# A change to a kernel

A Trainium2 kernel in Tile for eight cores. Each change is traced through the code before it is run; then its result is given, and at the end why.

## The inputs

From the reference program:

~~~python
D_MODEL = 1024
BATCH = 1
SEQ = 512
DEPTH = 1
D_PLE = 256
N_ATTN_HEADS = 8
HEAD_DIM = 64
D_ATTN = N_ATTN_HEADS * HEAD_DIM
N_GMLP_GROUPS = 8
GMLP_GROUP_DIM = 64
D_GMLP = N_GMLP_GROUPS * GMLP_GROUP_DIM
D_MIX = D_ATTN + D_GMLP
D_IN_PROJ = 3 * D_ATTN + 2 * D_GMLP
D_FF = 4 * D_MODEL
MOBA_BLOCK = 256
MOBA_TOPK = 3
Q_CHUNK = 128
GMLP_CHUNK = 128
ROPE_THETA = 500000.0
ROPE_DIM = HEAD_DIM // 4
NORM_EPS = 1e-6
NEG_INF = -1e30
kernel_name = "hymba_moba_gmlp_hybrid_layer"
_drawn_inputs = setup_float32
def setup_float32(seed: int = 0) -> dict:
    key = jax.random.key(0)
    ks = jax.random.split(key, 20)
    f32 = jnp.float32
    def nrm(k, shape, scale):
        return jax.random.normal(k, shape, f32) * scale
    def gain(k, shape):
        return 1.0 + 0.05 * jax.random.normal(k, shape, f32)
    return {
        "x": jax.random.normal(ks[0], (BATCH, SEQ, D_MODEL), f32),
        "p": jax.random.normal(ks[1], (DEPTH, BATCH, SEQ, D_PLE), f32),
        "mix_pre_g": gain(ks[2], (DEPTH, D_MODEL)),
        "w_in": nrm(ks[3], (DEPTH, D_MODEL, D_IN_PROJ), D_MODEL ** -0.5),
        "gmlp_ln_g": gain(ks[4], (DEPTH, D_GMLP)),
        "gmlp_ln_b": nrm(ks[5], (DEPTH, D_GMLP), 0.02),
        "w_s": nrm(ks[6], (DEPTH, N_GMLP_GROUPS, GMLP_CHUNK, GMLP_CHUNK), GMLP_CHUNK ** -0.5),
        "b_s": 1.0 + 0.1 * jax.random.normal(ks[7], (DEPTH, N_GMLP_GROUPS, GMLP_CHUNK), f32),
        "attn_out_g": gain(ks[8], (DEPTH, D_ATTN)),
        "gmlp_out_g": gain(ks[9], (DEPTH, D_GMLP)),
        "w_o": nrm(ks[10], (DEPTH, D_MIX, D_MODEL), D_MIX ** -0.5),
        "mix_post_g": gain(ks[11], (DEPTH, D_MODEL)),
        "mlp_pre_g": gain(ks[12], (DEPTH, D_MODEL)),
        "w_up": nrm(ks[13], (DEPTH, D_MODEL, D_FF), D_MODEL ** -0.5),
        "w_down": nrm(ks[14], (DEPTH, D_FF, D_MODEL), D_FF ** -0.5),
        "mlp_post_g": gain(ks[15], (DEPTH, D_MODEL)),
        "w_ple": nrm(ks[16], (DEPTH, D_PLE, D_MODEL), D_PLE ** -0.5),
        "w_ple_gate": nrm(ks[17], (DEPTH, D_MODEL, D_MODEL), D_MODEL ** -0.5),
        "b_ple_gate": nrm(ks[18], (DEPTH, D_MODEL), 0.02),
        "ple_post_g": gain(ks[19], (DEPTH, D_MODEL)),
    }
def setup_float32(seed=0):
    import zlib
    import numpy as np
    out = dict(_drawn_inputs(seed))
    spreads = {}
    factors = {}
    for name, (base, spread) in spreads.items():
        noise = np.random.default_rng([zlib.crc32(name.encode()), seed]).standard_normal(out[name].shape)
        drawn = base * np.exp(spread * noise) if base else spread * noise
        out[name] = __import__('jax').numpy.asarray(drawn.astype(out[name].dtype))
    for name, factor in factors.items():
        out[name] = (out[name] * factor).astype(out[name].dtype)
    return out
def setup_inputs():
    return {k: jnp.asarray(v).astype(jnp.bfloat16) for k, v in setup_float32(0).items()}
~~~

## The kernel

This version passes the check below.

~~~python
import numpy as np
import ml_dtypes
from concourse import mybir
import concourse.bass as bass
F32 = mybir.dt.float32
BF = mybir.dt.bfloat16
AF = mybir.ActivationFunctionType
ALU = mybir.AluOpType
AX = mybir.AxisListType
W8 = ("core_a", "core_b", "hbm")
G8 = [list(range(8))]
EPS = 1e-6
NEG = -1e30
def input_shard_spec():
    return {
        "gmlp_ln_g": (None, W8),
        "gmlp_ln_b": (None, W8),
        "w_s": (None, W8, None, None),
        "b_s": (None, W8, None),
        "w_up": (None, None, W8),
        "w_down": (None, W8, None),
    }
def _tables():
    pos = np.arange(512, dtype=np.float32)
    half = 8
    inv = np.float32(500000.0) ** (-np.arange(half, dtype=np.float32) / np.float32(half))
    ang = pos[:, None] * inv[None, :].astype(np.float32)
    cos, sin = np.cos(ang), np.sin(ang)
    c16 = np.concatenate([cos, cos], 1).reshape(4, 128, 16).transpose(1, 0, 2)
    s16 = np.concatenate([-sin, sin], 1).reshape(4, 128, 16).transpose(1, 0, 2)
    i = np.arange(128)
    quad = (i[:, None] % 32 == i[None, :] % 32).astype(np.float32)
    f32 = np.concatenate([c16.reshape(128, 64), s16.reshape(128, 64), quad], 1).astype(np.float32)
    ident = np.eye(128, dtype=np.float32)
    cmask = np.where(i[None, :] <= i[:, None], 0.0, NEG).astype(np.float32)
    tril_t = (i[:, None] <= i[None, :]).astype(np.float32)
    sel = np.zeros((128, 2, 32), np.float32)
    for r in range(8):
        for k in range(16):
            for m in range(2):
                sel[r * 16 + k, m, m * 16 + k] = 1
    ind = np.zeros((128, 2), np.float32)
    ind[:64, 0] = 1
    ind[64:, 1] = 1
    ones = np.zeros((128, 64), np.float32)
    ones[0] = 1
    qind = np.zeros((128, 128), np.float32)
    for q in range(4):
        qind[q, q * 32:(q + 1) * 32] = 1
    b16 = np.concatenate([cmask, tril_t, sel.reshape(128, 64), ones, ind, qind], 1).astype(ml_dtypes.bfloat16)
    return f32, b16, ident.astype(ml_dtypes.bfloat16)
def kernel(tc, ins, outs):
    nc = tc.nc
    out = outs[0]
    V, S, P, T, SP = nc.vector, nc.scalar, nc.gpsimd, nc.tensor, nc.sync
    f32np, b16np, idnp = _tables()
    f32d = nc.inline_tensor(f32np, name="tab_f32")
    b16d = nc.inline_tensor(b16np, name="tab_b16")
    idd = nc.inline_tensor(idnp, name="tab_id")
    E = mybir.EngineType
    with tc.sbuf_pool(name="sb", bufs=1) as sb, tc.psum_pool(name="ps", bufs=1) as psp:
        def st(shape, dt, name, bufs=1):
            return sb.tile(shape, dt, name=name, bufs=bufs)
        def pa(shape=(128, 512), dt=F32):
            return psp.tile(list(shape), dt, name="pa", tag="pa", bufs=4)
        def pt(shape, dt=BF):
            return psp.tile(list(shape), dt, name="pt", tag="pt", bufs=2)
        def pm(shape, dt=F32):
            return psp.tile(list(shape), dt, name="pm", tag="pm", bufs=1)
        def po(shape, dt=F32):
            return psp.tile(list(shape), dt, name="po", tag="po", bufs=1)
        xs = [st([128, 1024], BF, f"x{c}") for c in range(4)]
        win = st([128, 8, 5, 64], BF, "win")
        ident_t = st([128, 128], BF, "ident")
        cb = st([128, 514], BF, "cb")
        cf = st([128, 256], F32, "cf")
        gst = st([32, 128], BF, "gst")
        ws = st([128, 128], BF, "ws")
        lng = st([128, 64], BF, "lng")
        lnb = st([128, 64], BF, "lnb")
        bsr = st([1, 128], BF, "bsr")
        G4 = st([4, 4, 256], BF, "G4")
        xr = st([64, 1024], BF, "xr")
        psb = st([64, 256], BF, "psb")
        wo = st([128, 8, 1024], BF, "wo")
        wup = st([128, 8, 512], BF, "wup")
        wdn = st([128, 4, 1024], BF, "wdn")
        wple = st([128, 2, 1024], BF, "wple")
        wgt = st([128, 8, 1024], BF, "wgt")
        def load_x(eng, c):
            eng.dma_start(out=xs[c][:], in_=ins["x"][0, c * 128:(c + 1) * 128, :])
        S.dma_start(out=ident_t[:], in_=idd[:])
        load_x(SP, 0)
        load_x(S, 1)
        P.dma_start(out=gst[0:8, :], in_=ins["mix_pre_g"][0].rearrange("(k p) -> k p", p=128))
        pid_s = SP.partition_id()
        pid_a = S.partition_id()
        w5 = ins["w_in"][0].rearrange("(kt p) (b h d) -> p kt b h d", p=128, b=5, h=8)
        for kt in range(8):
            eng, pid = (SP, pid_s) if kt % 2 == 0 else (S, pid_a)
            eng.dma_start(out=win[:, kt],
                          in_=w5[:, kt, :, bass.ds(pid, 1), :].rearrange("p b o d -> p b (o d)"))
        S.preload_act_table(AF.Gelu)
        SP.dma_start(out=cf[:], in_=f32d[:])
        load_x(SP, 2)
        SP.dma_start(out=cb[:], in_=b16d[:])
        SP.dma_start(out=ws[:], in_=ins["w_s"][0, 0])
        load_x(SP, 3)
        P.dma_start(out=lnb[:], in_=ins["gmlp_ln_b"][0:1, :].broadcast_to([128, 64]))
        P.dma_start(out=bsr[:], in_=ins["b_s"][0, 0:1, :])
        P.dma_start(out=lng[:], in_=ins["gmlp_ln_g"][0:1, :].broadcast_to([128, 64]))
        P.dma_start(out=gst[16:24, 0:64], in_=ins["attn_out_g"][0].rearrange("(k p) -> k p", p=64))
        P.dma_start(out=gst[16:24, 64:128], in_=ins["gmlp_out_g"][0].rearrange("(k p) -> k p", p=64))
        P.dma_start(out=gst[24:32, :], in_=ins["mlp_post_g"][0].rearrange("(k p) -> k p", p=128))
        P.dma_start(out=gst[8:16, :], in_=ins["mlp_pre_g"][0].rearrange("(k p) -> k p", p=128))
        for j, nm_ in enumerate(("mix_post_g", "mlp_post_g", "ple_post_g", "b_ple_gate")):
            P.dma_start(out=G4[:, j, :], in_=ins[nm_][0].rearrange("(q f) -> q f", q=4))
        wov = ins["w_o"][0].rearrange("(b r d) n -> b d r n", b=2, d=64)
        def load_wo(b, r):
            SP.dma_start(out=wo[b * 64:(b + 1) * 64, r:r + 2, :], in_=wov[b, :, r:r + 2, :])
        def load_wo2(r):
            V.memset(wo[:, r:r + 2, 0:1], 0.0)
            load_wo(0, r)
            load_wo(1, r)
        def load_xr():
            V.memset(xr[:, 0:1], 0.0)
            for i in range(2):
                SP.dma_start(out=xr[i * 32:(i + 1) * 32, :], in_=ins["x"][0, bass.ds(pid_s * 32 + i * 256, 32), :])
        wupv = ins["w_up"][0].rearrange("(k p) n -> p k n", p=128)
        wdnv = ins["w_down"][0].rearrange("(k p) n -> p k n", p=128)
        wgtv = ins["w_ple_gate"][0].rearrange("(k p) n -> p k n", p=128)
        def load_wup(k):
            V.memset(wup[:, k:k + 2, 0:1], 0.0)
            SP.dma_start(out=wup[:, k:k + 2, :], in_=wupv[:, k:k + 2, :])
        def load_wdn(f):
            V.memset(wdn[:, f, 0:1], 0.0)
            SP.dma_start(out=wdn[:, f, :], in_=wdnv[:, f, :])
        def load_psb():
            for i in range(2):
                SP.dma_start(out=psb[i * 32:(i + 1) * 32, :], in_=ins["p"][0, 0, bass.ds(pid_s * 32 + i * 256, 32), :])
        def load_ple():
            V.memset(wple[:, :, 0:1], 0.0)
            for k in range(2):
                SP.dma_start(out=wple[:, k, :], in_=ins["w_ple"][0, k * 128:(k + 1) * 128, :])
        def load_wgt(k):
            V.memset(wgt[:, k, 0:1], 0.0)
            SP.dma_start(out=wgt[:, k, :], in_=wgtv[:, k, :])
        wz = st([128, 512], BF, "wz")
        V.memset(wz[:], 0.5)
        ident = ident_t[:]
        cmask = cb[:, 0:128]
        trilt = cb[:, 128:256]
        sel = cb[:, 256:320].rearrange("p (m c) -> p m c", m=2)
        ones1 = cb[0:1, 320:384]
        ind = cb[:, 384:386]
        qind = cb[0:4, 386:514]
        C16 = cf[:, 0:64].rearrange("p (c o d) -> p c o d", c=4, o=1)
        S16 = cf[:, 64:128].rearrange("p (c o d) -> p c o d", c=4, o=1)
        quad = cf[:, 128:256]
        nhalf = st([128, 4], F32, "nhalf")
        V.memset(nhalf[:], -0.5)
        H = range(2)
        st_src = [st([128, 2, 6], F32, f"st_src{i}") for i in H]
        st_all = [st([128, 8, 2, 6], F32, f"st_all{i}") for i in H]
        mixT = [st([128, 256], BF, f"mixT{i}") for i in H]
        mixA = [st([128, 8, 32], BF, f"mixA{i}") for i in H]
        hTm = [st([128, 8, 32], BF, f"hTm{i}") for i in H]
        hTa = [st([128, 8, 8, 32], BF, f"hTa{i}") for i in H]
        part = [st([128, 1024], BF, f"part{m}") for m in range(4)]
        pall = [st([128, 1024], BF, f"pall{m}") for m in range(4)]
        ob = [st([128, 256], BF, f"ob{i}") for i in H]
        oall = [st([128, 8, 256], BF, f"oall{i}") for i in H]
        opieces = {0: ((0, 128),), 1: tuple((q * 32, q * 32 + 32) for q in range(4))}
        so = [t[:] for t in st_all + mixA + hTa + pall] + [oall[i][a:b] for i in H for a, b in opieces[i]]
        with tc.collective(replica_groups=G8, shared_outs=so, sems=len(so)) as cc, \
                tc.manual_schedule(engines={E.PE, E.DVE, E.Activation}):
            sem_it = iter(cc.sems)
            def bcast(dst, src, **kw):
                sm = next(sem_it)
                inc = cc.remote_dma_broadcast_einops(dst, src, remote_sem=sm, **kw)
                return sm, inc
            def warm(n, wp=None):
                if wp is None:
                    wp = pa()[:]
                for _ in range(n):
                    T.matmul(wp, lhsT=wz[:, 0:wp.shape[0]], rhs=wz[:, 0:wp.shape[1]], start=True, stop=True)
            def v2(name, w=1, dt=F32):
                return [st([128, w], dt, f"{name}{i}") for i in H]
            ssx = v2("ssx", 2)
            ms = v2("ms", 2)
            rx = v2("rx", 2)
            A = [st([128, 2, 320], BF, f"A{i}") for i in H]
            qkT = [st([64, 2, 256], BF, f"qkT{i}") for i in H]
            uT = [st([128, 256], BF, f"uT{i}") for i in H]
            xT = [st([128, 8, 128], BF, f"xT{c}") for c in range(4)]
            gT = st([128, 32], F32, "gT")
            pj = {}
            tpx = {}
            def x_sq(c, eng):
                jk = st([128, 1024], BF, "jk", bufs=2)
                acc = ssx[c // 2][:, c % 2:c % 2 + 1]
                if eng is S:
                    S.activation(jk[:], xs[c][:], AF.Square, accum_out=acc)
                else:
                    eng.scalar_tensor_tensor(jk[:], xs[c][:], 1.0, xs[c][:], ALU.mult, ALU.mult, accum_out=acc)
            def x_tr(c):
                tpx[c] = pt([128, 8, 128]) if c < 2 else pa([128, 8, 128], BF)
                for k in range(8):
                    T.transpose(tpx[c][:, k, :], xs[c][:, k * 128:(k + 1) * 128], ident)
            def x_cp(c, a=0, b=8):
                V.tensor_tensor(xT[c][:, a:b, :], tpx[c][:, a:b, :],
                                gT[:, a:b].rearrange("p (k o) -> p k o", o=1).broadcast_to([128, b - a, 128]), ALU.mult)
            def x_r(i):
                V.tensor_scalar(ms[i][:], ssx[i][:], 1.0 / 1024, EPS, ALU.mult, ALU.add)
                P.tensor_tensor(rx[i][:], ms[i][:], nhalf[:, 0:2], ALU.pow)
            def proj(ks, cs):
                for k in ks:
                    for c in cs:
                        T.matmul(pj[c][:], lhsT=xT[c][:, k, :], rhs=win[:, k].rearrange("p b d -> p (b d)"),
                                 start=(k == 0), stop=(k == 7))
            def evac(c):
                V.tensor_scalar(A[c // 2][:, c % 2, 0:192], pj[c][:, 0:192], rx[c // 2][:, c % 2:c % 2 + 1], None, ALU.mult)
            def gelu(c):
                S.activation(A[c // 2][:, c % 2, 192:320], pj[c][:, 192:320], AF.Gelu, scale=rx[c // 2][:, c % 2:c % 2 + 1])
            def rope(i):
                qk = A[i][:, :, 0:128].rearrange("p c (b d) -> p c b d", b=2)
                t1 = st([128, 2, 2, 16], F32, "t1", bufs=2)
                t2 = st([128, 2, 2, 16], F32, "t2", bufs=2)
                cs = slice(2 * i, 2 * i + 2)
                V.tensor_tensor(t1[:], qk[:, :, :, 0:16], C16[:, cs].broadcast_to([128, 2, 2, 16]), ALU.mult)
                V.tensor_tensor(t2[:, :, :, 0:8], qk[:, :, :, 8:16], S16[:, cs, :, 0:8].broadcast_to([128, 2, 2, 8]), ALU.mult)
                V.tensor_tensor(t2[:, :, :, 8:16], qk[:, :, :, 0:8], S16[:, cs, :, 8:16].broadcast_to([128, 2, 2, 8]), ALU.mult)
                V.tensor_tensor(qk[:, :, :, 0:16], t1[:], t2[:], ALU.add)
            def stats(i):
                for j in H:
                    V.bn_stats(st_src[i][:, j, :], A[i][:, j, 256:320])
                sm, inc = bcast(st_all[i][:].rearrange("p r c s -> p r (c s)"), st_src[i][:].rearrange("p c s -> p (c s)"),
                                repeat="R p f -> S p R f")
                cc.wait_inc(sm, inc, acquire=[st_all[i][:]])
            def qk_tr(i):
                qps = pt([64, 2, 2, 128])
                for j in H:
                    for b in H:
                        T.transpose(qps[:, b, j, :], A[i][:, j, b * 64:(b + 1) * 64], ident)
                V.tensor_scalar(qkT[i][:, 0, :], qps[:, 0].rearrange("p j d -> p (j d)"), 0.125, None, ALU.mult)
                V.tensor_copy(qkT[i][:, 1, :], qps[:, 1].rearrange("p j d -> p (j d)"))
            for i in H:
                V.memset(uT[i][0:64, :], 1.0)
            def u_tr(i):
                ups = pt([128, 2, 128])
                for j in H:
                    T.transpose(ups[64:128, j, :], A[i][:, j, 192:256], ident)
                S.copy(uT[i][64:128, :], ups[64:128].rearrange("p j d -> p (j d)"))
            sps = {}
            def scores(c):
                sp = sps[c] = pa()
                qT = qkT[c // 2][:, 0, (c % 2) * 128:(c % 2 + 1) * 128]
                lo = 0
                if c >= 2:
                    T.matmul(sp[:, 0:256], lhsT=qT, rhs=qkT[0][:, 1, :], start=True, stop=False)
                    lo = 256
                n = (c + 1) * 128
                T.matmul(sp[:, lo:n], lhsT=qT, rhs=qkT[c // 2][:, 1, 0:n - lo], start=(c < 2), stop=False)
                T.matmul(sp[:, c * 128:n], lhsT=ident, rhs=cmask, start=False, stop=True)
            prs = [st([128, 512], BF, f"pr{c}") for c in range(4)]
            pTs = [st([128, 4, 128], BF, f"pT{c}") for c in range(4)]
            nms = [st([128, 1], F32, f"nms{c}") for c in range(4)]
            rss = [st([128, 1], F32, f"rss{c}") for c in range(4)]
            ris = [st([128, 1], F32, f"ris{c}") for c in range(4)]
            def mx(c):
                V.tensor_reduce(nms[c][:], sps[c][:, 0:(c + 1) * 128], AX.X, ALU.max, negate=True)
            def ex(c):
                n = (c + 1) * 128
                S.activation(prs[c][:, 0:n], sps[c][:, 0:n], AF.Exp, bias=nms[c][:, 0:1], accum_out=rss[c][:])
            def psc(c, eng):
                n = (c + 1) * 128
                V.reciprocal(ris[c][:], rss[c][:])
                eng.tensor_scalar(prs[c][:, 0:n], prs[c][:, 0:n], ris[c][:, 0:1], None, ALU.mult)
            def ptr(c, cp):
                pps = pt([128, 4, 128])
                for k in range(c + 1):
                    T.transpose(pps[:, k, :], prs[c][:, k * 128:(k + 1) * 128], ident)
                cp(pTs[c][:, 0:c + 1, :], pps[:, 0:c + 1, :])
            psM = {}
            wsT = st([128, 128], BF, "wsT")
            def ws_prep():
                wsT_ps = pt([128, 128])
                T.transpose(wsT_ps[:], ws[:], ident)
                V.tensor_tensor(wsT[:], wsT_ps[:], trilt, ALU.mult)
            def g_bias(i):
                psM[i] = po([128, 256])
                w2 = wsT[:].rearrange("p (o t) -> p o t", o=1).broadcast_to([128, 2, 128])
                b2 = bsr[:].rearrange("p (o t) -> p o t", o=1).broadcast_to([1, 2, 128])
                T.matmul(psM[i][64:128, :], lhsT=lnb[:], rhs=w2, start=True, stop=False)
                T.matmul(psM[i][64:128, :], lhsT=ones1, rhs=b2, start=False, stop=False)
            def pv(c):
                j = c % 2
                for k in range(c + 1):
                    T.matmul(psM[c // 2][0:64, j * 128:(j + 1) * 128], lhsT=A[k // 2][:, k % 2, 128:192], rhs=pTs[c][:, k, :], start=(k == 0), stop=(k == c))
            mv = [st([128, 2, 2], F32, f"mv{i}") for i in H]
            lv, rl = v2("lv", 2), v2("rl", 2)
            vn = [st([128, 2, 64], BF, f"vn{i}") for i in H]
            vg = [st([128, 2, 64], BF, f"vg{i}") for i in H]
            def aggr(i):
                for j in H:
                    V.bn_aggr(mv[i][:, j, :], st_all[i][:, :, j, :])
                V.tensor_scalar(lv[i][:], mv[i][:, :, 1], EPS, None, ALU.add)
                P.tensor_tensor(rl[i][:], lv[i][:], nhalf[:, 0:2], ALU.pow)
            def ln_apply(i):
                for j in H:
                    V.tensor_scalar(vn[i][:, j, :], A[i][:, j, 256:320], mv[i][:, j, 0:1], rl[i][:, j:j + 1], ALU.subtract, ALU.mult)
                V.tensor_tensor(vg[i][:], vn[i][:], lng[:].rearrange("p (o d) -> p o d", o=1).broadcast_to([128, 2, 64]), ALU.mult)
            def g_mm(i):
                for j in H:
                    T.matmul(psM[i][64:128, j * 128:(j + 1) * 128], lhsT=vg[i][:, j, :], rhs=wsT[:], start=False, stop=(j == 1))
            def mix_out(i):
                V.tensor_tensor(mixT[i][:], psM[i][:], uT[i][:], ALU.mult)
                sm, inc = bcast(mixA[i][:], mixT[i][:].rearrange("p (s f) -> p s f", s=8), rearrange="R p S f -> S p R f")
                cc.wait_inc(sm, inc, acquire=[mixA[i][:]])
            grow = [st([128, 256], F32, f"grow{j}") for j in range(3)]
            xmy = v2("xmy", 256)
            def gains():
                gT_ps2 = pt([128, 32])
                T.transpose(gT_ps2[:], gst[:], ident[0:32, 0:32])
                V.tensor_copy(gT[:, 8:32], gT_ps2[:, 8:32])
            def rows(j):
                if j < 3:
                    gp = pa([128, 256])
                    T.matmul(gp[:], lhsT=qind, rhs=G4[:, j, :], start=True, stop=True)
                    S.copy(grow[j][:], gp[:])
                else:
                    i = j - 3
                    xp = pa([128, 256])
                    for q in range(4):
                        T.matmul(xp[q * 32:(q + 1) * 32, :], lhsT=ident[0:64, i * 32:(i + 1) * 32], rhs=xr[:, q * 256:(q + 1) * 256],
                                 start=True, stop=True)
                    S.copy(xmy[i][:], xp[:])
            mixG = [st([128, 8, 32], BF, f"mixG{i}") for i in H]
            sq = [st([128, 8, 32], BF, f"sq{i}") for i in H]
            mrag, rag = v2("mrag", 2), v2("rag", 2)
            psA, psB = {}, {}
            o1, o, og, h1 = v2("o1_", 256), v2("o_", 256), v2("og_", 256), v2("h1_", 256)
            h1b = v2("h1b_", 256, BF)
            h1T = [st([128, 8, 32], BF, f"h1T{i}") for i in H]
            ss1, m1, r1 = v2("ss1_"), v2("m1_"), v2("r1_")
            ss2, t2_, e2 = v2("ss2_"), v2("tt2_"), v2("e2_")
            jq = st([128, 256], BF, "jq")
            jv = st([128, 256], BF, "jv")
            def quad_sum(ss):
                pp = pm([128, 1])
                T.matmul(pp[:], lhsT=quad, rhs=ss, start=True, stop=True)
                return pp
            def wo_a(i):
                S.activation(sq[i][:], mixA[i][:], AF.Square)
                V.tensor_tensor(mixG[i][:], mixA[i][:], gT[:, 16:24].rearrange("p (r o) -> p r o", o=1).broadcast_to([128, 8, 32]), ALU.mult)
            def wo_stat(i):
                rps = pm([128, 2])
                for r in range(8):
                    for q in range(4):
                        T.matmul(rps[q * 32:(q + 1) * 32, :], lhsT=sq[i][:, r, :], rhs=ind, start=(r == 0), stop=(r == 7))
                V.tensor_scalar(mrag[i][:], rps[:], 1.0 / 512, EPS, ALU.mult, ALU.add)
                P.tensor_tensor(rag[i][:], mrag[i][:], nhalf[:, 0:2], ALU.pow)
            def wo_mm(i):
                psA[i], psB[i] = pa([128, 256]), pa([128, 256])
                for r in range(8):
                    for q in range(4):
                        for b, ps in ((0, psA[i]), (1, psB[i])):
                            T.matmul(ps[q * 32:(q + 1) * 32, :], lhsT=mixG[i][b * 64:(b + 1) * 64, r, :],
                                     rhs=wo[b * 64:(b + 1) * 64, r, q * 256:(q + 1) * 256], start=(r == 0), stop=(r == 7))
            def wo_b(i):
                S.activation(o1[i][:], psA[i][:], AF.Copy, scale=rag[i][:, 0:1])
                V.scalar_tensor_tensor(o[i][:], psB[i][:], rag[i][:, 1:2], o1[i][:], ALU.mult, ALU.add)
                V.scalar_tensor_tensor(jv[:], o[i][:], 1.0, o[i][:], ALU.mult, ALU.mult, accum_out=ss1[i][:])
                P.tensor_tensor(og[i][:], o[i][:], grow[0][:], ALU.mult)
            def wo_c(i):
                pp = quad_sum(ss1[i][:])
                V.tensor_scalar(m1[i][:], pp[:], 1.0 / 1024, EPS, ALU.mult, ALU.add)
                P.tensor_tensor(r1[i][:], m1[i][:], nhalf[:, 0:1], ALU.pow)
            def wo_d(i):
                V.scalar_tensor_tensor(h1b[i][:], og[i][:], r1[i][:, 0:1], xmy[i][:], ALU.mult, ALU.add)
                hps = pt([128, 2, 4, 32])
                for j in range(2):
                    T.transpose(hps[:, j].rearrange("p q i -> p (q i)"), h1b[i][:, j * 128:(j + 1) * 128], ident)
                V.tensor_tensor(hTm[i][:].rearrange("p (q j) i -> p q j i", j=2), hps[:].rearrange("p j q i -> p q j i"),
                                gT[:, 8:16].rearrange("p (q j o) -> p q j o", q=4, o=1).broadcast_to([128, 4, 2, 32]), ALU.mult)
                S.copy(h1T[i][:].rearrange("p (q j) i -> p q j i", j=2), hps[:].rearrange("p j q i -> p q j i"))
                sm, inc = bcast(hTa[i][:].rearrange("p r k i -> p r (k i)"), hTm[i][:].rearrange("p k i -> p (k i)"), repeat="R p f -> S p R f")
                cc.wait_inc(sm, inc, acquire=[hTa[i][:]])
            def h1_a(i):
                V.scalar_tensor_tensor(h1[i][:], og[i][:], r1[i][:, 0:1], xmy[i][:], ALU.mult, ALU.add)
                V.scalar_tensor_tensor(jv[:], h1[i][:], 1.0, h1[i][:], ALU.mult, ALU.mult, accum_out=ss2[i][:])
            def h1_b(i):
                pp = quad_sum(ss2[i][:])
                V.tensor_scalar(t2_[i][:], pp[:], 1.0 / 1024, EPS, ALU.mult, ALU.add)
                V.scalar_tensor_tensor(e2[i][:], t2_[i][:], EPS, t2_[i][:], ALU.mult, ALU.mult)
            ple = v2("ple_", 256)
            pTt = st([128, 2, 64], BF, "pTt")
            ffT = st([128, 4, 4, 8, 16], BF, "ffT")
            def ple_tr():
                ppt = pt([128, 2, 64])
                for k in range(2):
                    T.transpose(ppt[:, k, :], psb[:, k * 128:(k + 1) * 128], ident[0:64, 0:64])
                V.tensor_copy(pTt[:], ppt[:])
            def ple_proj(i):
                plp = pa([128, 256])
                for k in range(2):
                    for q in range(4):
                        T.matmul(plp[q * 32:(q + 1) * 32, :], lhsT=pTt[:, k, i * 32:(i + 1) * 32], rhs=wple[:, k, q * 256:(q + 1) * 256],
                                 start=(k == 0), stop=(k == 1))
                S.activation(ple[i][:], plp[:], AF.Copy, scale=0.5)
            def up(i, f):
                ups = pa([128, 256])
                for k in range(8):
                    T.matmul(ups[:], lhsT=wup[:, k, f * 128:(f + 1) * 128], rhs=hTa[i][:, :, k, :], start=(k == 0), stop=(k == 7))
                rl1 = st([128, 256], F32, "relu", bufs=2)
                S.activation(rl1[:], ups[:], AF.Relu)
                rv = rl1[:].rearrange("p (r m k) -> p m r k", r=8, m=2)
                V.tensor_tensor(ffT[:, f, i * 2:i * 2 + 2], rv, rv, ALU.mult)
            def down(m, h):
                dn = pa()
                for f in range(4):
                    T.matmul(dn[:], lhsT=ffT[:, f, m].rearrange("p r k -> p (r k)"),
                             rhs=wdn[:, f, h * 512:(h + 1) * 512], start=(f == 0), stop=(f == 3))
                (V.tensor_copy if h == 0 else S.copy)(part[m][:, h * 512:(h + 1) * 512], dn[:])
            def send(m):
                sm, inc = bcast(pall[m][:], part[m][:], rearrange="R (S i) f -> S (R i) f")
                cc.wait_inc(sm, inc, acquire=[pall[m][:]])
            yps, zps, yTp, zcp = {}, {}, {}, {}
            yg, h2, th, t4, tg = v2("yg_", 256), v2("h2_", 256), v2("th_", 256), v2("t4_", 256), v2("tg_", 256)
            zh, zc = v2("zh_", 256), v2("zc_", 256)
            yT = [st([128, 8, 32], BF, f"yT{i}") for i in H]
            ss3, m3, s3, ss4, m4, r4 = v2("ss3_"), v2("m3_"), v2("s3_"), v2("ss4_"), v2("m4_"), v2("r4_")
            def gate_mm(zp, lT, first):
                for k in range(8):
                    for q in range(4):
                        T.matmul(zp[q * 32:(q + 1) * 32, :], lhsT=lT[:, k, :], rhs=wgt[:, k, q * 256:(q + 1) * 256],
                                 start=(first and k == 0), stop=(k == 7))
            def z_h(i):
                zp = pa([128, 256])
                T.matmul(zp[:], lhsT=qind, rhs=G4[:, 3, :], start=True, stop=False)
                gate_mm(zp, h1T[i], False)
                S.copy(zh[i][:], zp[:])
            def y_tr(i, mm):
                if mm == 0:
                    yTp[i] = po([128, 8, 32])
                    yps[i] = pt([128, 256], F32)
                for k in range(8):
                    T.matmul(yTp[i][:, k, mm * 16:(mm + 1) * 16], lhsT=pall[i * 2 + mm][:, k * 128:(k + 1) * 128],
                             rhs=sel[:, mm, mm * 16:(mm + 1) * 16], start=True, stop=True)
            def y_row(i, mm):
                for q in range(4):
                    T.matmul(yps[i][q * 32:(q + 1) * 32, :], lhsT=sel[:, mm, :], rhs=pall[i * 2 + mm][:, q * 256:(q + 1) * 256],
                             start=(mm == 0), stop=(mm == 1))
            def y_ev(i):
                V.tensor_tensor(yT[i][:], yTp[i][:], gT[:, 24:32].rearrange("p (k o) -> p k o", o=1).broadcast_to([128, 8, 32]), ALU.mult)
            def y_gate(i):
                zcp[i] = pa([128, 256])
                gate_mm(zcp[i], yT[i], True)
            def y_norm(i):
                S.activation(jq[:], yps[i][:], AF.Square, accum_out=ss3[i][:])
                pp = quad_sum(ss3[i][:])
                V.tensor_scalar(m3[i][:], pp[:], 1.0 / 1024, e2[i][:, 0:1], ALU.mult, ALU.add)
                P.tensor_tensor(s3[i][:], m3[i][:], nhalf[:, 0:1], ALU.pow)
                V.tensor_tensor(yg[i][:], yps[i][:], grow[1][:], ALU.mult)
                V.scalar_tensor_tensor(h2[i][:], yg[i][:], s3[i][:, 0:1], h1[i][:], ALU.mult, ALU.add)
            def p_sig(i):
                V.scalar_tensor_tensor(zc[i][:], zcp[i][:], s3[i][:, 0:1], zh[i][:], ALU.mult, ALU.add)
                S.activation(th[i][:], zc[i][:], AF.Tanh, scale=0.5)
                V.scalar_tensor_tensor(t4[i][:], th[i][:], 1.0, ple[i][:], ALU.add, ALU.mult)
                S.activation(jq[:], t4[i][:], AF.Square, accum_out=ss4[i][:])
                V.tensor_tensor(tg[i][:], t4[i][:], grow[2][:], ALU.mult)
            def p_fin(i):
                pp = quad_sum(ss4[i][:])
                V.tensor_scalar(m4[i][:], pp[:], 1.0 / 1024, EPS, ALU.mult, ALU.add)
                P.tensor_tensor(r4[i][:], m4[i][:], nhalf[:, 0:1], ALU.pow)
                V.scalar_tensor_tensor(ob[i][:], tg[i][:], r4[i][:, 0:1], h2[i][:], ALU.mult, ALU.add)
                ov = out[0].rearrange("(i R r) (q f) -> i q r R f", R=8, i=2, q=4)
                sent = []
                for a, b in opieces[i]:
                    sent.append(bcast(oall[i][a:b], ob[i][a:b], repeat="R p f -> S p R f"))
                for (a, b), (sm, inc) in zip(opieces[i], sent):
                    cc.wait_inc(sm, inc, acquire=[oall[i][a:b]])
                    for q in range(a // 32, b // 32):
                        (SP if q % 2 == 0 or i == 0 else S).dma_start(out=ov[i, q], in_=oall[i][q * 32:(q + 1) * 32])
            pj[0], pj[1] = pa([128, 320]), pa([128, 320])
            wq = pa()
            warm(5, wq[:])
            gT_ps = pt([128, 8])
            T.transpose(gT_ps[:], gst[0:8, :], ident[0:8, 0:8])
            V.tensor_copy(gT[:, 0:8], gT_ps[:])
            for c in H:
                x_sq(c, (V, S)[c])
                x_tr(c)
                warm(1, wq[:])
            x_cp(0, 0, 4)
            x_cp(0, 4, 8)
            proj(range(2), [0])
            warm(1, wq[:])
            x_cp(1, 0, 4)
            x_r(0)
            x_cp(1, 4, 8)
            proj(range(2), [1])
            warm(1, wq[:])
            for k in range(2, 8, 2):
                proj(range(k, k + 2), [0])
                proj(range(k, k + 2), [1])
                warm(1, wq[:])
            evac(0)
            gelu(0)
            evac(1)
            gelu(1)
            x_sq(2, S)
            S.preload_act_table(AF.Exp)
            x_tr(2)
            rope(0)
            qk_tr(0)
            stats(0)
            load_wo2(0)
            load_xr()
            scores(0)
            scores(1)
            u_tr(0)
            x_cp(2, 0, 4)
            mx(0)
            ex(0)
            mx(1)
            load_wo2(2)
            ex(1)
            x_tr(3)
            x_sq(3, S)
            ws_prep()
            psc(0, V)
            psc(1, V)
            load_wo2(4)
            ptr(0, V.tensor_copy)
            ptr(1, V.tensor_copy)
            g_bias(0)
            aggr(0)
            x_cp(2, 4, 8)
            pj[2], pj[3] = pa([128, 320]), pa([128, 320])
            pv(0)
            pv(1)
            ln_apply(0)
            g_mm(0)
            proj(range(8), [2])
            mix_out(0)
            load_wo2(6)
            load_wup(0)
            load_wup(2)
            S.preload_act_table(AF.Gelu)
            x_r(1)
            x_cp(3)
            proj(range(8), [3])
            gains()
            rows(0)
            rows(3)
            evac(2)
            gelu(2)
            wo_a(0)
            evac(3)
            gelu(3)
            rope(1)
            load_wup(4)
            load_wup(6)
            wo_stat(0)
            wo_mm(0)
            qk_tr(1)
            stats(1)
            load_wdn(0)
            load_wdn(1)
            wo_b(0)
            S.preload_act_table(AF.Exp)
            scores(2)
            wo_c(0)
            scores(3)
            wo_d(0)
            load_wdn(2)
            u_tr(1)
            mx(2)
            ex(2)
            mx(3)
            ex(3)
            psc(2, V)
            psc(3, V)
            load_wdn(3)
            ptr(2, S.copy)
            ptr(3, V.tensor_copy)
            g_bias(1)
            aggr(1)
            pv(2)
            pv(3)
            ln_apply(1)
            g_mm(1)
            mix_out(1)
            load_psb()
            load_ple()
            h1_a(0)
            rows(1)
            rows(2)
            rows(4)
            up(0, 0)
            h1_b(0)
            up(0, 1)
            wo_a(1)
            wo_stat(1)
            wo_mm(1)
            wo_b(1)
            load_wgt(0)
            load_wgt(1)
            up(0, 2)
            wo_c(1)
            up(0, 3)
            wo_d(1)
            load_wgt(2)
            h1_a(1)
            down(0, 0)
            h1_b(1)
            load_wgt(3)
            load_wgt(4)
            down(0, 1)
            send(0)
            load_wgt(5)
            down(1, 0)
            down(1, 1)
            send(1)
            load_wgt(6)
            load_wgt(7)
            up(1, 0)
            up(1, 1)
            ple_tr()
            ple_proj(0)
            ple_proj(1)
            up(1, 2)
            up(1, 3)
            z_h(0)
            y_tr(0, 0)
            y_row(0, 0)
            y_tr(0, 1)
            y_row(0, 1)
            y_ev(0)
            down(2, 0)
            down(2, 1)
            send(2)
            y_norm(0)
            down(3, 0)
            down(3, 1)
            send(3)
            z_h(1)
            y_gate(0)
            p_sig(0)
            y_tr(1, 0)
            y_row(1, 0)
            p_fin(0)
            warm(4)
            y_tr(1, 1)
            y_row(1, 1)
            y_ev(1)
            y_gate(1)
            y_norm(1)
            p_sig(1)
            p_fin(1)
~~~

## The check

Each version is built for the chip and then run in the instruction-level simulator with its race detector on. The run must end, and the outputs must be finite and agree with the reference within bounds. A version can fail by a data race, a semaphore race, a deadlock, NaN or inf, wrong values, a read of memory that it has not written, or a refusal by the build. The simulator fills memory that was never written with NaN and refuses most reads of bytes that still belong to an earlier tile. Tile gives a tile its slot at its first write; tiles of one tag take their slots in the order in which the code first writes them, while other ready work may be reordered; a deadlock over slots is found when the kernel is built.

## Change 1, to the kernel above

~~~diff
--- before.py
+++ after.py
@@ -94,13 +94,13 @@
         load_x(S, 1)
         P.dma_start(out=gst[0:8, :], in_=ins["mix_pre_g"][0].rearrange("(k p) -> k p", p=128))
         pid_s = SP.partition_id()
+        S.preload_act_table(AF.Gelu)
         pid_a = S.partition_id()
         w5 = ins["w_in"][0].rearrange("(kt p) (b h d) -> p kt b h d", p=128, b=5, h=8)
         for kt in range(8):
             eng, pid = (SP, pid_s) if kt % 2 == 0 else (S, pid_a)
             eng.dma_start(out=win[:, kt],
                           in_=w5[:, kt, :, bass.ds(pid, 1), :].rearrange("p b o d -> p b (o d)"))
-        S.preload_act_table(AF.Gelu)
         SP.dma_start(out=cf[:], in_=f32d[:])
         load_x(SP, 2)
         SP.dma_start(out=cb[:], in_=b16d[:])
@@ -485,26 +485,25 @@
             pj[0], pj[1] = pa([128, 320]), pa([128, 320])
             wq = pa()
             warm(5, wq[:])
+            x_sq(0, S)
+            x_tr(0)
             gT_ps = pt([128, 8])
             T.transpose(gT_ps[:], gst[0:8, :], ident[0:8, 0:8])
             V.tensor_copy(gT[:, 0:8], gT_ps[:])
-            for c in H:
-                x_sq(c, (V, S)[c])
-                x_tr(c)
-                warm(1, wq[:])
+            x_sq(1, S)
             x_cp(0, 0, 4)
             x_cp(0, 4, 8)
+            x_tr(1)
             proj(range(2), [0])
+            x_cp(1, 0, 4)
+            x_cp(1, 4, 8)
+            x_r(0)
             warm(1, wq[:])
-            x_cp(1, 0, 4)
-            x_r(0)
-            x_cp(1, 4, 8)
             proj(range(2), [1])
-            warm(1, wq[:])
             for k in range(2, 8, 2):
+                warm(1, wq[:])
                 proj(range(k, k + 2), [0])
                 proj(range(k, k + 2), [1])
-                warm(1, wq[:])
             evac(0)
             gelu(0)
             evac(1)
@@ -526,55 +525,57 @@
             mx(1)
             load_wo2(2)
             ex(1)
-            x_tr(3)
-            x_sq(3, S)
+            pj[2], pj[3] = pa([128, 320]), pa([128, 320])
+            proj(range(4), [2])
             ws_prep()
+            aggr(0)
+            x_cp(2, 4, 6)
             psc(0, V)
             psc(1, V)
             load_wo2(4)
+            x_cp(2, 6, 8)
             ptr(0, V.tensor_copy)
             ptr(1, V.tensor_copy)
             g_bias(0)
-            aggr(0)
-            x_cp(2, 4, 8)
-            pj[2], pj[3] = pa([128, 320]), pa([128, 320])
+            proj(range(4, 8), [2])
             pv(0)
             pv(1)
             ln_apply(0)
             g_mm(0)
-            proj(range(8), [2])
             mix_out(0)
             load_wo2(6)
             load_wup(0)
             load_wup(2)
+            x_sq(3, S)
             S.preload_act_table(AF.Gelu)
+            x_tr(3)
+            evac(2)
+            gelu(2)
             x_r(1)
             x_cp(3)
-            proj(range(8), [3])
             gains()
             rows(0)
             rows(3)
-            evac(2)
-            gelu(2)
             wo_a(0)
+            wo_stat(0)
+            wo_mm(0)
+            proj(range(8), [3])
+            wo_b(0)
             evac(3)
             gelu(3)
+            wo_c(0)
             rope(1)
             load_wup(4)
             load_wup(6)
-            wo_stat(0)
-            wo_mm(0)
-            qk_tr(1)
+            wo_d(0)
+            load_wdn(2)
             stats(1)
             load_wdn(0)
             load_wdn(1)
-            wo_b(0)
             S.preload_act_table(AF.Exp)
+            qk_tr(1)
             scores(2)
-            wo_c(0)
             scores(3)
-            wo_d(0)
-            load_wdn(2)
             u_tr(1)
             mx(2)
             ex(2)
~~~

### Trace

1. The hunks, in order.
   - Hunk 1: `S.preload_act_table(AF.Gelu)` moves ahead of the `win` loads on the Activation queue.
   - Hunk 2 (opening): `x_sq(0, ...)` goes from V to S. `x_tr(0)` moves ahead of the `gT_ps` transpose, and `x_tr(1)` behind `x_cp(0, ...)`. `x_r(0)` follows both halves of `x_cp(1)`, and the `warm(1, wq[:])` calls move, with three of the seven dropped. It touches tags pt and pa, `ssx0`, `gT`, `xT0`, `xT1`.
   - Hunk 3a: `pj[2], pj[3] = pa(...)` and `proj(range(4), [2])` move up after `ex(1)`. `aggr(0)` moves up, `x_cp(2, 4, 8)` is split at 6, and `proj(range(4, 8), [2])` comes after `g_bias(0)`.
   - Hunk 3b: `x_sq(3, S)` and `x_tr(3)` move down past `mix_out(0)`. `evac(2)` and `gelu(2)` move up to directly after `x_tr(3)`. `x_r(1)` and `x_cp(3)` stay, so they now follow them.
   - Hunk 3c: `wo_stat(0)`, `wo_mm(0)` precede `proj(range(8), [3])`. `wo_b`, `wo_c`, `wo_d` of half 0 move up, `stats(1)` now follows `wo_d(0)`, and `qk_tr(1)` follows `stats(1)` and the Exp preload.

2. Hunk 1. Does the moved preload lose the Gelu table before use? The Squares `x_sq(0, S)`, `x_sq(1, S)` run before `gelu(0)`. The Trainium skill's ScalarE page says that the back end puts a table load before every activation that needs one. The preload is therefore a matter of time, and no data depends on its place.

3. Opening, tag pt with two slots. First writes in order: `tpx[0]` (`x_tr(0)`), `gT_ps`, `tpx[1]` (`x_tr(1)`).
   - Could the third wait for ever? It needs `tpx[0]` or `gT_ps` released. `gT_ps` ends at `V.tensor_copy(gT[:, 0:8], gT_ps[:])`, and that copy precedes everything that reads `gT`.
   - `x_cp(0, 0, 4)` and `x_cp(0, 4, 8)` then read `tpx[0]` and `gT`, both written. `x_tr(1)` proceeds, and `x_cp(1, ...)` follows it. There is no cycle.

4. Opening, data. `proj(range(2), [0])` reads `xT[0][:, 0:2]`, written by `x_cp(0, 0, 4)`. `proj(range(2), [1])` comes after both `x_cp(1, ...)` calls. The loop k = 2, 4, 6 covers k = 2..7, with `stop` at 7. `x_r(0)` reads both columns of `ssx[0]`: column 0 from `x_sq(0, S)` and column 1 from `x_sq(1, S)`, both written earlier in code. `evac(0)` and `gelu(0)` come after `x_r(0)`, so `rx[0]` is written before it is read. Tag "jk" has two buffers and each use is a dead output of its own Square. Closed.

5. Tag pa, four slots, over hunk 3a. First writes: `wq`, `pj[0]`, `pj[1]`, `tpx[2]`, `sps[0]`, `sps[1]`, `pj[2]`.
   - `wq` ends at the last `warm(1, wq[:])`, so `sps[0]` has a slot. `pj[0]` and `pj[1]` end at `gelu(0)` and `gelu(1)`, so `sps[1]` and `pj[2]` have slots.
   - Does `pj[2]` wait for something behind it on PE? The live tiles at that point are `tpx[2]` (until `x_cp(2, 6, 8)`), `sps[0]`, `sps[1]`. That is three, and the fourth slot is the one of `pj[0]`/`pj[1]`. No cycle.

6. `proj(range(4), [2])` reads `xT[2][:, 0:4]`, written by `x_cp(2, 0, 4)` before `mx(0)`. `proj(range(4, 8), [2])` reads k = 4..7, written by `x_cp(2, 4, 6)` and `x_cp(2, 6, 8)`. Does the split group lose its partial sum? `pj[2]` holds a PSUM bank of its own, so no other `start=True` clears its bits between k = 3 and k = 4. The transposes and `g_bias(0)` write pt and po tiles. Closed.

7. `aggr(0)` earlier: it reads `st_all[0]`, whose wait stands in `stats(0)` before `load_wo2(0)`. `rl[0]` is read in `ln_apply(0)`, later. Closed.

8. Hunk 3b, the moved reads in `evac(2)` and `gelu(2)`. The new order is:
   `x_sq(3, S)`, `S.preload_act_table(AF.Gelu)`, `x_tr(3)`, `evac(2)`, `gelu(2)`, `x_r(1)`, `x_cp(3)`.
   - With c = 2, `evac` is `V.tensor_scalar(A[1][:, 0, 0:192], pj[2][:, 0:192], rx[1][:, 0:1], None, ALU.mult)`. `gelu(2)` uses `scale=rx[1][:, 0:1]`.
   - Who writes `rx[1]`? `rx = v2("rx", 2)` makes two separate tiles, `rx0` and `rx1`. The only writer is `P.tensor_tensor(rx[i][:], ms[i][:], nhalf[:, 0:2], ALU.pow)` in `x_r(i)`.
   - Calls of `x_r`: `x_r(0)` in the opening writes `rx0` alone. `x_r(1)` is the only call with i = 1, and it comes after `gelu(2)`.
   - Could reordering save it? Dependencies follow the order in which the code traces accesses. The two reads come first, so the `pow` on gpsimd is a write after a read and is held behind them. DVE and Activation are moreover under `manual_schedule`, so their order is as written.
   - The read of `rx1` column 0 therefore has no earlier write on any schedule. Before the change `x_r(1)` preceded `evac(2)`.

9. The form of that failure. `rx1` has one buffer under its own name and gets its slot at its first write, which lies after the reads. The scalar operand read is thus of memory never written, and the simulator fills such memory with NaN. If that read went through, NaN would pass to `A[1][:, 0, :]`, then to q, k and v of chunk 2. The first event is the unwritten read itself.

10. Remaining pa order: `tpx[3]`, `gp` of `rows(0)`, `xp` of `rows(3)`, `psA[0]`, `psB[0]`, `pj[3]`. `pj[2]` ends at `gelu(2)`, `tpx[3]` at `x_cp(3)`, `gp` and `xp` at their `S.copy`. When `pj[3]` is written, only `psA[0]` and `psB[0]` need be live. No slot cycle is found.

11. Hunk 3c data. `wo_a(0)` reads `gT[:, 16:24]` after `gains()`. `wo_b(0)` reads `grow[0]` after `rows(0)`, and `wo_d(0)` reads `xmy[0]` after `rows(3)` and `r1[0]` after `wo_c(0)`. `evac(3)` and `gelu(3)` come after `x_r(1)`. `stats(1)` reads `A[1][:, j, 256:320]` for j = 0 and 1 after both gelus, and `qk_tr(1)` follows `rope(1)`.

12. Semaphores. `wo_d(0)` now takes its `next(sem_it)` before `stats(1)` does. Each `bcast` keeps its own `sm` and its `wait_inc` uses that same one, identically on all eight cores. Closed.

13. Weighing: slots, semaphores and the split accumulation hold. One fault is certain on every schedule: `evac(2)` and `gelu(2)` read `rx[1]` ahead of its only writer, `x_r(1)`. A read of never-written memory is forecast, with NaN as the less likely label for the same fault.

Verdict before the run: it reads memory that it has not written, or goes out of bounds (chance of passing: 2 in 100).

### Result

The version read memory that it had not written, or went out of bounds.

~~~text
concourse.bass_interp.WorkerFailure: Worker process crashed during simulation: 1 (exit code 1), 2 (exit code 1), 3 (exit code 1), 4 (exit code 1), 5 (exit code 1), 6 (exit code 1), 7 (exit code 1), 8 (exit code 1)
Worker 1 raised RuntimeError: Attempt to read data for sbuf tensor rx1_192 (id: 58) accessed memory that's uninitialized
(The other workers' errors are in this exception's `raised`, and on stderr.)
~~~

## Trying a fix

Steps 8 and 9 found this fault. The message's `rx1_192` is the tile `rx1`, that is `rx[1]`, and "uninitialized" fits the reads in `evac(2)` and `gelu(2)` ahead of `x_r(1)`. The repair must move `x_r(1)` above both and still after `x_sq(3, S)`, which supplies its second column.

~~~diff
--- before.py
+++ after.py
@@ -550,7 +550,7 @@
             S.preload_act_table(AF.Gelu)
             x_tr(3)
+            x_r(1)
             evac(2)
             gelu(2)
-            x_r(1)
             x_cp(3)
             gains()
~~~

Both columns of `ssx[1]` are written by `x_sq(2, S)` and `x_sq(3, S)` before `x_r(1)`, so `rx[1]` is complete when `evac(2)` reads it. The move writes no PSUM tile, so the slot order stays as traced. `x_r(1)` needs nothing that comes after it in the code, so no cycle arises. What remains is a fault in the reordered second half or its broadcasts that the early stop hid; none is found in the code. Chance of passing: 90 in 100.

The patched version passed the check.

The patch cures the fault: the read of `rx[1]` now follows its writer, and the check passed; the patched version was not run on a chip. The rest of the change stays, no hunk tested alone. `evac(2)` again waits for `x_sq(3, S)`, as it did before the change, because `x_r(1)` reads both columns of `ssx[1]`. "The repair must move `x_r(1)` above both" is too strong: by the code, a separate computation of column 0 of `rx[1]` after `x_sq(2, S)` would also put the write before both reads.

## Why change 1 failed

The rule comes from the message and the check's description: a scalar or scale operand, such as `rx[1]` here, must be written before it is read. Dependencies follow the traced order, so a read traced ahead of its only writer waits for nothing. Before the change `x_r(1)` stood ahead of `evac(2)`, which protected both reads.

A chip would be harmed too: by the code, nothing has put the norm factor there, so chunk 2's projections are scaled by whatever bytes lie in SBUF (not run).

The trace in hindsight. Step 8 decided it, and step 9 gave the form that the message confirms.

Loose: step 5, "The live tiles at that point are `tpx[2]` (until `x_cp(2, 6, 8)`), `sps[0]`, `sps[1]`. That is three, and the fourth slot is the one of `pj[0]`/`pj[1]`." Three is an upper bound, which PE may meet when it gets there: `sps[0]` and `sps[1]` are last read by `ex(0)` and `ex(1)`, which precede `proj(range(4), [2])` in the code, so of the three only `tpx[2]` has a reader still to come. The step's conclusion, no cycle, stands.

The patched version settles the doubts on slots, the split accumulation and the `sem_it` order in the check.

To carry over. When a read is moved up, find the call that first writes each operand it reads and check that it still comes first; a helper that fills both columns at once stays behind with the later input.
